# A change to a kernel

A Trainium2 kernel in Tile. Each change is traced through the code before it is run; then its result is given, and at the end why.

## The inputs

From the reference program:

~~~python
D_MODEL = 1024
BATCH = 1
SEQ = 2048
DEPTH = 1
DEC_BATCH = 8
DEC_SEQ = 16
PAST_LEN = 256
CHUNK = 64
SGU_LEN = 128
SGU_GROUPS = 8
SGU_WIDTH = 512
SGU_GDIM = SGU_WIDTH // SGU_GROUPS
N_HEADS = 8
N_KV_HEADS = 4
HEAD_DIM = 64
GROUP = N_HEADS // N_KV_HEADS
ATT_WIDTH = N_HEADS * HEAD_DIM
KV_WIDTH = N_KV_HEADS * HEAD_DIM
N_IDX_HEADS = 8
IDX_DIM = 64
TOPK_MAX = 256
Q_BLOCK = 128
RMS_EPS = 1e-6
LN_EPS = 1e-5
SPLIT_SIZES = (SGU_WIDTH, SGU_WIDTH, SGU_WIDTH,
               ATT_WIDTH, KV_WIDTH, KV_WIDTH, ATT_WIDTH,
               N_IDX_HEADS * IDX_DIM, IDX_DIM, N_IDX_HEADS,
               D_MODEL, D_MODEL)
IN_WIDTH = (3 * SGU_WIDTH + 2 * ATT_WIDTH + 2 * KV_WIDTH
            + N_IDX_HEADS * IDX_DIM + IDX_DIM + N_IDX_HEADS + 2 * D_MODEL)
kernel_name = "chunk_causal_gmlp_dsa_hybrid_step"
_first_inputs = setup_inputs
_narrow_inputs = setup_inputs
_drawn_inputs = setup_inputs
def setup_inputs(seed: int = 0) -> dict:
    key = jax.random.key(seed)
    ks = jax.random.split(key, 18)
    f32 = jnp.float32
    nrm = lambda k, s: jax.random.normal(k, s, f32)
    return {
        "x_prompt": nrm(ks[0], (BATCH, SEQ, D_MODEL)),
        "x_sample": nrm(ks[1], (DEC_BATCH, DEC_SEQ, D_MODEL)),
        "cache_k": nrm(ks[2], (DEPTH, DEC_BATCH, PAST_LEN, N_KV_HEADS, HEAD_DIM)),
        "cache_v": nrm(ks[3], (DEPTH, DEC_BATCH, PAST_LEN, N_KV_HEADS, HEAD_DIM)),
        "cache_kidx": nrm(ks[4], (DEPTH, DEC_BATCH, PAST_LEN, IDX_DIM)),
        "norm_g": 1.0 + 0.02 * nrm(ks[5], (DEPTH, D_MODEL)),
        "w_in": nrm(ks[6], (DEPTH, D_MODEL, IN_WIDTH)) * D_MODEL ** -0.5,
        "sgu_ln_g": 1.0 + 0.02 * nrm(ks[7], (DEPTH, SGU_WIDTH)),
        "sgu_ln_b": 0.02 * nrm(ks[8], (DEPTH, SGU_WIDTH)),
        "sgu_w": nrm(ks[9], (DEPTH, SGU_GROUPS, SGU_LEN, SGU_LEN)) * SGU_LEN ** -0.5,
        "sgu_b": 1.0 + 0.02 * nrm(ks[10], (DEPTH, SGU_GROUPS, SGU_LEN)),
        "w_pa": nrm(ks[11], (DEPTH, SGU_WIDTH, D_MODEL)) * SGU_WIDTH ** -0.5,
        "w_pb": nrm(ks[12], (DEPTH, ATT_WIDTH, D_MODEL)) * ATT_WIDTH ** -0.5,
        "w_out": nrm(ks[13], (DEPTH, D_MODEL, D_MODEL)) * D_MODEL ** -0.5,
        "final_g": 1.0 + 0.02 * nrm(ks[14], (D_MODEL,)),
    }
def setup_inputs(seed=0):
    import zlib
    import numpy as np
    out = dict(_first_inputs(seed))
    spreads = {}
    factors = {}
    for name, (base, spread) in spreads.items():
        noise = np.random.default_rng([zlib.crc32(name.encode()), seed]).standard_normal(out[name].shape)
        drawn = base * np.exp(spread * noise) if base else spread * noise
        out[name] = __import__('jax').numpy.asarray(drawn.astype(out[name].dtype))
    for name, factor in factors.items():
        out[name] = (out[name] * factor).astype(out[name].dtype)
    return out
def setup_inputs(seed=0):
    out = dict(_narrow_inputs(seed))
    wider = {'sgu_ln_g': 3.22, 'sgu_ln_b': 3.33, 'sgu_b': 12.0, 'final_g': 3.23}
    for name, times in wider.items():
        mean = out[name].mean()
        out[name] = (mean + times * (out[name] - mean)).astype(out[name].dtype)
    return out
def setup_inputs(seed=0):
    import zlib
    import numpy as np
    out = dict(_drawn_inputs(seed))
    spreads = {}
    factors = {}
    for name, (base, spread) in spreads.items():
        noise = np.random.default_rng([zlib.crc32(name.encode()), seed]).standard_normal(out[name].shape)
        drawn = base * np.exp(spread * noise) if base else spread * noise
        out[name] = __import__('jax').numpy.asarray(drawn.astype(out[name].dtype))
    for name, factor in factors.items():
        out[name] = (out[name] * factor).astype(out[name].dtype)
    return out
~~~

## The kernel

This version passes the check below. Parts that the changes do not touch are left out, as marked.

~~~python
from contextlib import ExitStack
import concourse.bass as bass
import concourse.tile as tile
from concourse import mybir
from concourse._compat import with_exitstack
from concourse.masks import make_identity
F32 = mybir.dt.float32
F32R = mybir.dt.float32r
BF = mybir.dt.bfloat16
I32 = mybir.dt.int32
AF = mybir.ActivationFunctionType
OP = mybir.AluOpType
AX = mybir.AxisListType
P = 128
D = 1024
KD = D // P
S = 2048
NPT = S // P
NT = NPT + 1
H = 8
KV = 4
HD = 64
DB, DS, PAST = 8, 16, 256
LS = PAST + DS
TOPK = 256
TOPK_S = LS // 4
PAD_S = TOPK - TOPK_S
BIG = float(2.0 ** 100)
TOP = 3.0e38
RMS_EPS = 1e-6
LN_EPS = 1e-5
C_U, C_V, C_ZA, C_Q, C_K, C_VV, C_ZB, C_QI, C_KI, C_WI, C_GA, C_GB = (
    0, 512, 1024, 1536, 2048, 2304, 2560, 3072, 3584, 3648, 3656, 4680)
HALVES = [[[0, 1, 2], [3, 4, 5], [6, 7, 8]], [[9, 10, 11], [12, 13, 14], [15, 16]]]
GROUPS = HALVES[0] + HALVES[1]
GROUP_OF = {t: (g, i) for g, ts in enumerate(GROUPS) for i, t in enumerate(ts)}
def widths(n):
    m = n // P
    k = -(-m // 4)
    out, at = [], 0
    for i in range(k):
        w = (m // k + (i < m % k)) * P
        out.append((at, w))
        at += w
    return out
@with_exitstack
def encoder_step(ctx: ExitStack, tc: tile.TileContext, x_prompt, x_sample, cache_k, cache_v, cache_kidx,
# ... lines 48 to 51 left out
    ST = nc.sync
    PS = nc.sync
    BGL = nc.sync
    def bcast(ap, n):
        return bass.AP(tensor=ap.tensor, offset=ap.offset, ap=[[0, P], [1, n]])
    class Pool:
        def __init__(self, name, **kw):
            self.cm = tc.tile_pool(name=name, bufs=1, reuse_waits="tile", **kw)
            self.p = self.cm.__enter__()
            self.tile = self.p.tile
        def close(self):
            self.cm.__exit__(None, None, None)
    class Banks:
        def __init__(self):
            self.pool, self.n = None, {}
        def set(self, **n):
            if self.pool:
                self.pool.close()
            self.n = n
            self.pool = Pool("ps_" + "_".join(n), space=bass.MemoryType.PSUM) if n else None
        def __call__(self, tag):
            return self.pool.tile([P, 512], F32, tag=tag, name="ps_" + tag, bufs=self.n[tag])
    bank = Banks()
    perm = ctx.enter_context(tc.tile_pool(name="perm", bufs=1))
    dram = ctx.enter_context(tc.tile_pool(name="dram", bufs=1, space=bass.MemoryType.DRAM))
    tk = Pool("tk", side="right")
    ident = perm.tile([P, P], F32, name="ident")
    make_identity(nc, ident)
    fold = perm.tile([P, HD], F32, name="fold")
    nc.vector.tensor_tensor(fold, ident[:, :HD], ident[:, HD:], op=OP.add)
    wiw = perm.tile([P, NT, H], F32, name="wiw")
    kist = perm.tile([P, S], F32R, name="kist")
    epsr = perm.tile([P, 2], F32, name="epsr")
    nc.vector.memset(epsr[:, 0:1], RMS_EPS)
    nc.vector.memset(epsr[:, 1:2], LN_EPS)
    q_s = [dram.tile([4 * P, len(g) * P], F32, name=f"q_s{i}") for i, g in enumerate(GROUPS)]
    qi_s = [dram.tile([4 * P, len(g) * P], F32, name=f"qi_s{i}") for i, g in enumerate(GROUPS)]
    ma_s = [[dram.tile([P, len(g) * P], F32, name=f"ma_s{i}_{j}") for j in range(KD)] for i, g in enumerate(GROUPS)]
    gb_s = [[dram.tile([P, len(g) * P], F32, name=f"gb_s{i}_{j}") for j in range(KD)] for i, g in enumerate(GROUPS)]
    bt_s = [[dram.tile([4, P, P], F32, name=f"bt_s{t}") for t in g] for g in GROUPS]
    zb_s = [dram.tile([P, 512], F32, name=f"zb_s{t}") for t in range(NT)]
    pen_s = [dram.tile([P, S if t < NPT else LS], BF, name=f"pen_s{t}") for t in range(NT)]
    wi_s = dram.tile([P, H], F32, name="wi_s")
    bo_s = dram.tile([P, 512], F32, name="bo_s")
    def x_rows(t):
        return x_prompt[0, t * P:(t + 1) * P, :] if t < NPT else x_sample.rearrange("b s d -> (b s) d")
    def out_rows(prompt, sample, t, pat):
        if t < NPT:
            return prompt[0, 0, t * P:(t + 1) * P].rearrange(pat) if pat else prompt[0, 0, t * P:(t + 1) * P]
        v = sample[0].rearrange("b s h d -> (b s) (h d)") if pat else sample[0].rearrange("b s d -> (b s) d")
        return v
    def load_w(pool, srcs, nk, bufs=2, tag="w", stage=1):
        width = sum(s.shape[1] for s in srcs)
        w = pool.tile([P, nk, width], F32, tag=tag + "s", name="ws", bufs=stage)
        at = 0
# ... lines 107 to 110 left out
        wh = pool.tile([P, nk, width], F32R, tag=tag + "h", name="wh", bufs=bufs)
        nc.scalar.activation(wh, w, AF.Copy)
        wl = pool.tile([P, nk, width], F32R, tag=tag + "l", name="wl", bufs=bufs)
        nc.gpsimd.tensor_tensor(wl, w, wh.bitcast(F32), op=OP.subtract)
        return wh, wl
    def mm3(out, lh, ll, rh, rl, nk, cost):
        n = 0
        for k in range(nk):
            for a, b in ((lh, rh), (lh, rl), (ll, rh)):
                nc.tensor.matmul(out, a(k), b(k), start=(n == 0), stop=(n == 3 * nk - 1))
                n += 1
            if k % 2:
                yield cost * 2 / nk
    def split_hi(dst, src):
        nc.scalar.activation(dst, src, AF.Copy)
    def split_lo(dst, src, hi, eng=None):
        (eng or nc.vector).tensor_tensor(dst, src, hi.bitcast(F32), op=OP.subtract)
    def rms_scale(pool, x, out, g):
        junk = pool.tile([P, D], BF, tag="rjunk", name="rjunk", bufs=1)
        st = pool.tile([P, 4], F32, tag="rst", name="rst", bufs=4)
        nc.scalar.activation(junk, x, AF.Square, accum_out=st[:, 0:1])
        nc.scalar.activation(st[:, 1:2], st[:, 0:1], AF.Sqrt, bias=epsr[:, 0:1], scale=1.0 / D)
        nc.vector.reciprocal(st[:, 2:3], st[:, 1:2])
        nc.vector.scalar_tensor_tensor(out, x, st[:, 2:3], g, op0=OP.mult, op1=OP.mult)
    def cols(c, n=256):
        return w_in[0][:, c:c + n]
    def normed(half, hp, pool, xbufs=3):
        gbc = pool.tile([P, D], F32, name="gbc")
        sync.dma_start(gbc, bcast(norm_g[0], D))
        hT = {}
        for j, g in enumerate(HALVES[half]):
            gid = GROUP_OF[g[0]][0]
            n = len(g) * P
            hh = hp.tile([P, KD, n], F32R, tag=f"hh{j}", name="hh")
            hl = hp.tile([P, KD, n], F32R, tag=f"hl{j}", name="hl")
            hT[gid] = (hh, hl)
            for i, t in enumerate(g):
                x = pool.tile([P, D], F32, tag="x", name="x", bufs=xbufs)
                sync.dma_start(x, x_rows(t))
                rms_scale(pool, x, x, gbc)
                for c in range(2):
                    tp = bank("tr")
                    for k in range(4):
                        nc.tensor.transpose(tp[:, k * P:(k + 1) * P], x[:, (4 * c + k) * P:(4 * c + k + 1) * P], ident)
                    tv = tp.rearrange("p (k q) -> p k q", k=4)
                    o = (slice(None), slice(4 * c, 4 * c + 4), slice(i * P, (i + 1) * P))
                    split_hi(hh[o], tv)
                    split_lo(hl[o], tv, hh[o])
        return hT
    def rows(hT, out, t, w, c0, n):
        gid, i = GROUP_OF[t]
        hh, hl = hT[gid]
        wh, wl = w
        return mm3(out, lambda k: hh[:, k, i * P:(i + 1) * P], lambda k: hl[:, k, i * P:(i + 1) * P],
                   lambda k: wh[:, k, c0:c0 + n], lambda k: wl[:, k, c0:c0 + n], KD, 24 * n / 2400)
    def feats(hT, out, gid, w, c0):
        hh, hl = hT[gid]
        wh, wl = w
        return mm3(out, lambda k: wh[:, k, c0:c0 + P], lambda k: wl[:, k, c0:c0 + P],
                   lambda k: hh[:, k, :], lambda k: hl[:, k, :], KD, 24 * hh.shape[2] / 2400)
    def phase_p1(half, hT, p1, wp):
# ... lines 172 to 175 left out
        for gid, g in zip(gids, gs):
            k2s = []
            for i, t in enumerate(g):
                kk = p1.tile([P, 584], F32, tag="kk", name="kk", bufs=3)
                for j, w in enumerate((wa, wb)):
                    pk = bank("mm")
                    yield from rows(hT, pk[:, :292], t, w, 0, 292)
                    nc.scalar.activation(kk[:, 292 * j:292 * (j + 1)], pk[:, :292], AF.Copy)
                ST.dma_start(out_rows(o_k, s_k, t, "s h d -> s (h d)"), kk[:, :256])
                ST.dma_start(out_rows(o_ki, s_ki, t, None), kk[:, 256:320])
                ST.dma_start(out_rows(o_v, s_v, t, "s h d -> s (h d)"), kk[:, 328:])
                nc.vector.tensor_scalar(wiw[:, t, :], kk[:, 320:328], float(H ** -0.5), None, op0=OP.mult)
                if t < NPT:
                    k2 = p1.tile([P, 2, HD], F32, tag="k2", name="k2", bufs=3)
                    nc.vector.tensor_copy(k2, kk[:, None, 256:320].to_broadcast([P, 2, HD]))
                    k2s.append(k2)
                else:
                    PS.dma_start(wi_s, wiw[:, t, :])
            m, c0 = len(k2s) * P, g[0] * P
            tp = bank("tr")
            for i, k2 in enumerate(k2s):
                nc.tensor.transpose(tp[:, i * P:(i + 1) * P], k2.rearrange("p a d -> p (a d)"), ident)
            split_hi(kist[:, c0:c0 + m], tp[:, :m])
            split_lo(kist[HD:, c0:c0 + m], tp[HD:, :m], kist[HD:, c0:c0 + m])
        for c, dst in ((C_QI, qi_s), (C_Q, q_s)):
            for b in range(2):
                w = load_w(wp, [cols(c + 256 * b)], KD)
                for j in range(2):
                    for gid in gids:
                        n = len(GROUPS[gid]) * P
                        pq = bank("mm")
                        yield from feats(hT, pq[:, :n], gid, w, j * P)
                        sb = p1.tile([P, 512], F32, tag="ev", name="ev", bufs=3)
                        nc.scalar.activation(sb[:, :n], pq[:, :n], AF.Copy)
                        r = (2 * b + j) * P
                        ST.dma_start(dst[gid][r:r + P, :], sb[:, :n])
    def phase_p2(half, hT, at_gates=None):
        gs = HALVES[half]
        gids = [GROUP_OF[g[0]][0] for g in gs]
        tiles = [t for g in gs for t in g]
        nt = len(tiles)
        np_ = nt - half
        wp = Pool(f"wp2_{half}")
        p2 = Pool(f"p2_{half}")
        def pairs(c, b, use):
            w = load_w(wp, [cols(c + 256 * b)], KD)
            for i in range(0, nt, 2):
                m = min(2, nt - i)
                pm = bank("mm")
                for j in range(m):
                    yield from rows(hT, pm[:, j * 256:(j + 1) * 256], tiles[i + j], w, 0, 256)
                use(pm[:, :m * 256].rearrange("p (j c) -> p j c", j=m), i, m, b * 256)
        def gelu_to(dst, at):
            def use(pm, i, m, c0):
                nc.scalar.activation(dst[:, i:i + m, at:at + 256], pm, AF.Gelu_apprx_tanh)
            return use
        def gate_b(pm, i, m, c0):
            sb = p2.tile([P, 2, 256], F32, tag="ev", name="ev", bufs=2)
            nc.scalar.activation(sb[:, :m], pm, AF.Silu)
            for j in range(m):
                ST.dma_start(zb_s[tiles[i + j]][:, c0:c0 + 256], sb[:, j])
        lgb = p2.tile([P, 2, 512], F32, name="lgb")
        sync.dma_start(lgb[:, 0], bcast(ln_g[0], 512))
        sync.dma_start(lgb[:, 1], bcast(ln_b[0], 512))
        bsg = p2.tile([P, 8], F32, name="bsg")
        sync.dma_start(bsg, sgu_b[0].rearrange("g i -> i g"))
        wst = p2.tile([P, 8, P], F32, name="wst")
        wn = p2.tile([P, 8, P], F32, tag="ug", name="wn")
# ... lines 244 to 250 left out
        if half:
            wss = p2.tile([P, 8, P], F32, name="wss")
            nc.gpsimd.memset(wss, 0.0)
            bss = p2.tile([P, 8], F32, name="bss")
# ... lines 255 to 258 left out
        vn = p2.tile([P, nt, 512], F32, name="vn")
        for b in range(2):
            yield from pairs(C_V, b, gelu_to(vn, b * 256))
        st = p2.tile([P, 16, 6], F32, name="st")
        mv = p2.tile([P, 16, 2], F32, name="mv")
# ... lines 264 to 266 left out
        rs = p2.tile([P, 2, 16], F32, name="rs")
# ... lines 268 to 276 left out
        for b in range(2):
            ug = p2.tile([P, nt, 256], F32, tag="ug", name="ug")
# ... lines 279 to 298 left out
            def gate_a(pm, i, m, c0):
                sb = p2.tile([P, 2, 256], F32, tag="ev", name="ev", bufs=2)
                nc.scalar.activation(sb[:, :m], pm, AF.Silu)
                nc.gpsimd.tensor_tensor(ug[:, i:i + m], ug[:, i:i + m], sb[:, :m], op=OP.mult)
# ... lines 303 to 305 left out
            for gid, g in zip(gids, gs):
                i0 = tiles.index(g[0])
                m = len(g)
                at_s[gid, b] = dram.tile([2 * P, m * P], F32, name=f"at_s{gid}_{b}")
                for k in range(2):
# ... lines 311 to 313 left out
                    sb = p2.tile([P, 512], F32, tag="ev", name="ev", bufs=2)
# ... lines 315 to 323 left out
        def gate(w, gid):
            n = len(GROUPS[gid]) * P
            pq = bank("mm")
            yield from feats(hT, pq[:, :n], gid, w, 0)
            sb = p3.tile([P, 384], F32, tag="ev", name="ev", bufs=2)
            nc.scalar.activation(sb[:, :n], pq[:, :n], AF.Sigmoid)
            return sb[:, :n]
        def gates_b(r):
            w = load_w(wp, [cols(C_GB + P * r, P)], KD, tag="g")
            for gid in gids:
                sb = yield from gate(w, gid)
                ST.dma_start(gb_s[gid][r], sb)
# ... lines 336 to 338 left out
        for gid in gids:
            n = len(GROUPS[gid]) * P
            hi = p3.tile([P, 4, n], F32R, name=f"ah{gid}")
            lo = p3.tile([P, 4, n], F32R, name=f"al{gid}")
            for b in range(2):
                for k in range(2):
                    st = p3.tile([P, 384], F32, tag="ast", name="ast", bufs=2)
# ... lines 346 to 365 left out
    def q_load(pool, src, t, tag, bufs=1, eng=None):
        gid, i = GROUP_OF[t]
        q = pool.tile([P, H, P], F32R, tag=tag, name=tag, bufs=bufs)
        v = src[gid].rearrange("(h d) q -> d h q", d=HD)[:, :, i * P:(i + 1) * P]
        (eng or sync).dma_start(q[:HD].bitcast(F32), v)
        (eng or sync).dma_start(q[HD:].bitcast(F32), v)
        return q
    def pair_of(pool, q, tag, bufs=1):
        hi = pool.tile([P, H, P], F32R, tag=tag, name=tag, bufs=bufs)
        split_hi(hi, q.bitcast(F32))
        split_lo(q, q.bitcast(F32), hi)
        return hi, q
    def scores(t):
        L = (t + 1) * P
        q = q_load(tk, qi_s, t, "qi", eng=BGL)
        hi, lo = pair_of(tk, q, "qih")
        s = tk.tile([P, S], F32, tag="s", name="s", bufs=2)
        for h in range(H):
            for c, n in widths(L):
                pi = bank("ix")
                nc.tensor.matmul(pi[:, :n], hi[:, h, :], kist[:, c:c + n], start=True, stop=False)
                nc.tensor.matmul(pi[:, :n], lo[:, h, :], kist[:, c:c + n], start=False, stop=True)
                r = tk.tile([P, 512], F32, tag="r", name="r", bufs=2)
                nc.scalar.activation(r[:, :n], pi[:, :n], AF.Relu, scale=HD ** -0.5)
                if h == 0:
                    nc.vector.tensor_scalar(s[:, c:c + n], r[:, :n], wiw[:, t, h:h + 1], None, op0=OP.mult)
                else:
                    nc.vector.scalar_tensor_tensor(s[:, c:c + n], r[:, :n], wiw[:, t, h:h + 1], s[:, c:c + n],
                                                   op0=OP.mult, op1=OP.add)
                yield 0.07 + n * 1.04e-3
        nc.vector.memset(s[:HD, L - HD:L], -TOP)
        return s, L
    def scores_sample(lane):
        ck = tk.tile([P, DB, 2, HD], F32, tag="qi", name="ck")
        BGL.dma_start(ck, cache_kidx[0].rearrange("b (l p) d -> p b l d", p=P))
        nk = tk.tile([P, DB, HD], F32, tag="pen", name="nk")
        BGL.dma_start(nk[:DS], s_ki[0].rearrange("b s d -> s b d"))
        gid, gi = GROUP_OF[NPT]
        q = tk.tile([P, H, P], F32, tag="qih", name="qis")
        BGL.dma_start(q[:HD], qi_s[gid].rearrange("(h d) q -> d h q", d=HD)[:, :, gi * P:(gi + 1) * P])
        q2 = tk.tile([P, DB, H, DS], F32, tag=f"junk{lane}", name="q2")
        nc.gpsimd.tensor_copy(q2[:HD].rearrange("p b h s -> p h b s"), q[:HD].rearrange("p h (b s) -> p h b s", b=DB))
        wh = tk.tile([P, DB], F32, tag="wh", name="wh")
# ... lines 409 to 411 left out
        sel = tk.tile([P, 15 * DS], F32, tag="pre", name="sel")
        nc.vector.memset(sel, 0.0)
        nc.vector.tensor_reduce(sel[:, 7 * DS:8 * DS], ident.rearrange("p (h s) -> p s h", h=H), axis=AX.X, op=OP.add)
        s = tk.tile([P, S], F32, tag="s", name="s", bufs=2)
        pa = bank("ix")
        for b in range(DB):
            tp = bank("ix")
            for l in range(2):
                nc.tensor.transpose(tp[:HD, l * P:(l + 1) * P], ck[:, b, l, :], ident)
            nc.tensor.transpose(tp[:HD, PAST:LS], nk[:DS, b, :], ident[:DS, :DS])
            kt = tk.tile([P, LS], F32, tag="r", name="kt", bufs=2)
            nc.vector.tensor_copy(kt[:HD], tp[:HD, :LS])
            pi = bank("ix")
            nc.tensor.matmul(pi[:, :LS], q2[:HD, b].rearrange("p h s -> p (h s)"), kt[:HD], start=True, stop=True)
            r = tk.tile([P, LS], F32, tag="r", name="rs", bufs=2)
            nc.scalar.activation(r, pi[:, :LS], AF.Relu, scale=HD ** -0.5)
            rw = tk.tile([P, LS], F32, tag="eq", name="rw")
            nc.vector.tensor_scalar(rw, r, wh[:, b:b + 1], None, op0=OP.mult)
            nc.tensor.matmul(pa[:, :LS], sel[:, (7 - b) * DS:(15 - b) * DS], rw, start=(b == 0), stop=(b == DB - 1))
            yield 0.5
        nc.vector.tensor_copy(s[:, :LS], pa[:, :LS])
        nc.vector.memset(s[:, LS:LS + PAD_S], TOP)
        return s, LS + PAD_S
    taken = set()
    def take(*keys):
        while taken.intersection(keys):
            yield None
        taken.update(keys)
    def select(t, lane):
        keys = ("scores",) if t < NPT else ("scores", "mask")
        yield from take(*keys)
        s, L = yield from (scores(t) if t < NPT else scores_sample(lane))
        taken.difference_update(keys)
        junk = tk.tile([P, S], BF, tag=f"junk{lane}", name="junk")
        cand = tk.tile([P, 1], I32, tag=f"bc{lane}", name="bc")
        g = tk.tile([P, 1], I32, tag=f"bg{lane}", name="bg")
        cnt = tk.tile([P, 1], F32, tag=f"bn{lane}", name="bn")
        candf = cand.bitcast(F32)
        def count(thr, op, assist):
            if assist and L > 512:
                nc.vector.tensor_scalar(junk[:, :L], s[:, :L], thr, None, op0=op)
                nc.scalar.activation(junk[:, :L], junk[:, :L], AF.Copy, accum_out=cnt)
                return 0.07 + L * 0.52e-3
            nc.vector.tensor_scalar(junk[:, :L], s[:, :L], thr, 0.0, op0=op, op1=OP.add, accum_out=cnt)
            return 0.13 + L * 1.04e-3
        yield count(0.0, OP.is_ge, False)
        nc.vector.tensor_scalar(g, cnt, TOPK - 0.5, -1.0, op0=OP.is_lt, op1=OP.mult)
        nc.vector.tensor_scalar(cand, g, 1 << 30, None, op0=OP.bitwise_xor)
        for b in range(30, -1, -1):
            yield count(candf, OP.is_ge, b % 3 != lane)
            nc.vector.tensor_scalar(g, cnt, TOPK - 0.5, float(1 << b), op0=OP.is_lt, op1=OP.mult)
            nc.vector.scalar_tensor_tensor(cand, g, (1 << b) >> 1, cand, op0=OP.bitwise_xor, op1=OP.bitwise_xor)
            yield 0.15
        yield from take("mask")
        need = tk.tile([P, 1], F32, tag=f"bd{lane}", name="bd")
        last = tk.tile([P, 4], F32, tag=f"bl{lane}", name="bl")
        yield count(candf, OP.is_le, False)
        nc.vector.tensor_scalar(need, cnt, TOPK - L + 0.5, BIG, op0=OP.add, op1=OP.mult)
        pen = tk.tile([P, S], BF, tag="pen", name="pen")
        n = L if t < NPT else LS
        carry = 0.0
        for c in range(0, n, 512):
            m = min(512, n - c)
            eq = tk.tile([P, 512], F32, tag="eq", name="eq")
            pre = tk.tile([P, 512], F32, tag="pre", name="pre")
            nc.vector.tensor_scalar(eq[:, :m], s[:, c:c + m], candf, BIG, op0=OP.is_equal, op1=OP.mult)
            nc.vector.tensor_tensor_scan(pre[:, :m], eq[:, :m], eq[:, :m], carry, op0=OP.add, op1=OP.bypass)
            carry = last[:, c // 512:c // 512 + 1]
            nc.vector.tensor_copy(carry, pre[:, m - 1:m])
            yield m * 1.5e-3
            nc.vector.scalar_tensor_tensor(eq[:, :m], pre[:, :m], need, eq[:, :m], op0=OP.is_le, op1=OP.mult)
            nc.vector.scalar_tensor_tensor(pen[:, c:c + m], junk[:, c:c + m], BIG, eq[:, :m],
                                           op0=OP.mult, op1=OP.subtract)
            yield m * 2.1e-3
        PS.dma_start(pen_s[t][:, :n], pen[:, :n])
        taken.discard("mask")
    def select_all_of(ts):
        for t in ts:
            L = (t + 1) * P
            pen = tk.tile([P, S], BF, tag="pen", name="pen")
            nc.vector.memset(pen[:, :L], 0.0)
            nc.vector.memset(pen[:HD, L - HD:L], BIG)
            PS.dma_start(pen_s[t][:, :L], pen[:, :L])
            yield 0.5
    def b_store(bp, t, b, tag="tr"):
        tp = bank(tag)
        for k in range(4):
            nc.tensor.transpose(tp[:, k * P:(k + 1) * P], b[:, k * P:(k + 1) * P], ident)
        sb = bp.tile([P, 512], F32, tag="k2", name="bt", bufs=1)
        nc.scalar.activation(sb, tp, AF.Copy)
        gid, gi = GROUP_OF[t]
        ST.dma_start(bt_s[gid][gi].rearrange("k p q -> p k q"), sb.rearrange("p (k q) -> p k q", k=4))
    def load_kv(bp, kst, vst, t):
        kf = bp.tile([P, KV, HD], F32, tag="kf", name="kf", bufs=2)
        sync.dma_start(kf, o_k[0, 0, t * P:(t + 1) * P])
        k2 = bp.tile([P, KV, 2, HD], F32, tag="k2", name="k2", bufs=1)
        nc.vector.tensor_copy(k2, kf[:, :, None, :].to_broadcast([P, KV, 2, HD]))
        tp = bank("tr")
        for n in range(KV):
            nc.tensor.transpose(tp[:, n * P:(n + 1) * P], k2[:, n].rearrange("p a d -> p (a d)"), ident)
        tv = tp.rearrange("p (n l) -> p n l", n=KV)
        o = kst[:, :, t * P:(t + 1) * P]
        split_hi(o, tv)
        split_lo(o[HD:], tv[HD:], o[HD:])
        vf = bp.tile([P, KV, HD], F32, tag="vf", name="vf", bufs=1)
        sync.dma_start(vf, o_v[0, 0, t * P:(t + 1) * P])
        split_hi(vst[:, t, :, :HD], vf)
        split_lo(vst[:, t, :, HD:], vf, vst[:, t, :, :HD], nc.gpsimd)
    class Tile:
        pass
    def attend_load(bp, t):
        T = Tile()
        T.t, T.L = t, (t + 1) * P
        T.pen = bp.tile([P, S], BF, tag="pen", name="pen", bufs=2)
        sync.dma_start(T.pen[:, :T.L], pen_s[t][:, :T.L])
        T.hi, T.lo = pair_of(bp, q_load(bp, q_s, t, "q", 2), "qh", 2)
        T.zb = bp.tile([P, 512], F32, tag="zb", name="zb", bufs=1)
        sync.dma_start(T.zb, zb_s[t])
        T.rsum = bp.tile([P, H], F32, tag="rsum", name="rsum", bufs=2)
        T.p = {}
        return T
    def attend_logits(bp, kst, T, n):
        L = T.L
        cw = widths(L)
        for h in (2 * n, 2 * n + 1):
            sx = bp.tile([P, S], F32, tag="sx", name="sx", bufs=4)
            mx = bp.tile([P, 8], F32, tag="mx", name="mx", bufs=4)
            for i, (c, w) in enumerate(cw):
                pl = bank("mm")
                nc.tensor.matmul(pl[:, :w], T.hi[:, h, :], kst[:, n, c:c + w], start=True, stop=False)
                nc.tensor.matmul(pl[:, :w], T.lo[:, h, :], kst[:, n, c:c + w], start=False, stop=True)
                nc.vector.tensor_tensor_reduce(sx[:, c:c + w], pl[:, :w], T.pen[:, c:c + w], 1.0,
                                               -TOP if i == 0 else mx[:, i - 1:i], op0=OP.subtract, op1=OP.max,
                                               accum_out=mx[:, i:i + 1])
                yield w
            nc.vector.tensor_scalar(mx[:, 7:8], mx[:, len(cw) - 1:len(cw)], -(HD ** -0.5), None, op0=OP.mult)
            nc.scalar.activation(sx[:, :L], sx[:, :L], AF.Exp, bias=mx[:, 7:8], scale=HD ** -0.5,
                                 accum_out=T.rsum[:, h:h + 1])
            T.p[h] = sx
    POOL_TURNS = (0, 2)
    turn = [0]
    def attend_values(bp, vst, pob, T, n):
        t = T.t
        po = pob[:, 256 * (n % 2):256 * (n % 2) + 256]
        def first(l0, m):
            pr = (T.p[2 * n], T.p[2 * n + 1])
            tp = bank("tr")
            tv = tp.rearrange("p (l q) -> p l q", l=2)
            for l in range(m):
                for hh in range(2):
                    nc.tensor.transpose(tv[:, l, hh * P:(hh + 1) * P], pr[hh][:, (l0 + l) * P:(l0 + l + 1) * P], ident)
            ph = bp.tile([P, 2, 256], F32R, tag="pth", name="pth", bufs=4)
            pl = bp.tile([P, 2, 256], F32R, tag="ptl", name="ptl", bufs=4)
            turn[0] += 1
            if turn[0] % 5 in POOL_TURNS:
                pf = bp.tile([P, 2, 256], F32, tag="ptf", name="ptf", bufs=2)
                nc.scalar.activation(pf[:, :m], tv[:, :m], AF.Copy)
                nc.gpsimd.tensor_scalar(ph[:, :m], pf[:, :m], 1.0, 0.0, op0=OP.mult, op1=OP.add)
                split_lo(pl[:, :m], pf[:, :m], ph[:, :m], nc.gpsimd)
            else:
                split_hi(ph[:, :m], tv[:, :m])
                split_lo(pl[:, :m], tv[:, :m], ph[:, :m])
            return ph, pl
        def second(l0, m, pair):
            for l in range(m):
                for i, pp in enumerate(pair):
                    nc.tensor.matmul(po, vst[:, l0 + l, n, :], pp[:, l, :],
                                     start=(l0 + l == 0 and i == 0), stop=(l0 + l == t and i == 1))
            if l0 + m == t + 1:
                osb = bp.tile([P, 256], F32, tag="osb", name="osb", bufs=2)
                nc.scalar.activation(osb, po, AF.Copy)
                return osb
            return None
        def finish(osb):
            fo = bank("mm")
            for hh in range(2):
                nc.tensor.matmul(fo[:, hh * HD:(hh + 1) * HD], osb[:, hh * P:(hh + 1) * P], fold, start=True, stop=True)
            if n == 0:
                T.b = bp.tile([P, 512], F32, tag="b", name="b", bufs=2)
            rinv = bp.tile([P, 2], F32, tag="rinv", name="rinv", bufs=2)
            nc.vector.reciprocal(rinv, T.rsum[:, 2 * n:2 * n + 2])
            nc.vector.tensor_tensor(T.b[:, n * P:(n + 1) * P].rearrange("p (h d) -> p h d", h=2),
                                    fo[:, :P].rearrange("p (h d) -> p h d", h=2),
                                    rinv[:, :, None].to_broadcast([P, 2, HD]), op=OP.mult)
            if n == KV - 1:
                b = T.b
                nc.gpsimd.tensor_tensor(b, b, T.zb, op=OP.mult)
                late.append((T.t, b))
        return [(l0, min(2, t + 1 - l0), first, second, finish) for l0 in range(0, t + 1, 2)]
    late = []
    def phase_b(bp, tiles):
        kst = bp.tile([P, KV, S], F32R, name="kst")
        vst = bp.tile([P, NPT, KV, P], F32R, name="vst")
        pob = bank("po")
        queue, ends = [], []
        def step():
            l0, m, second, finish, pair = queue.pop(0)
            osb = second(l0, m, pair)
            if ends:
                f, o, wait = ends[0]
                if wait:
                    ends[0] = (f, o, wait - 1)
                else:
                    ends.pop(0)
                    f(o)
            if osb is not None:
                ends.append((finish, osb, 1))
        load_kv(bp, kst, vst, tiles[0])
        nxt = attend_load(bp, tiles[0])
        values = []
        for t in tiles:
            T = nxt
            for n in range(KV):
                lg = attend_logits(bp, kst, T, n)
                total, done, at = 2.0 * T.L, 0.0, 0
                left = True
                for j, (l0, m, first, second, finish) in enumerate(values):
                    queue.append((l0, m, second, finish, first(l0, m)))
                    yield m * 0.45
                    while left and done < total * (j + 1) / len(values) * 1.5:
                        w = next(lg, None)
                        if w is None:
                            left = False
                        else:
                            done += w
                            yield w * 0.85e-3
                    if len(queue) > 2:
                        step()
                        yield m * 0.45
                for w in lg:
                    yield w * 0.85e-3
                values = attend_values(bp, vst, pob, T, n)
                if n == 1 and t + 1 < NPT:
                    load_kv(bp, kst, vst, t + 1)
                    nxt = attend_load(bp, t + 1)
                if late and n == 2:
                    b_store(bp, *late.pop(0))
        for l0, m, first, second, finish in values:
            queue.append((l0, m, second, finish, first(l0, m)))
            if len(queue) > 2:
                step()
            yield m * 0.9
        while queue:
            step()
        while ends:
            f, o, _ = ends.pop(0)
            f(o)
        for a in late:
            b_store(bp, *a)
    def attend_sample():
        tk.close()
        bp = Pool("bs", side="right")
        q = q_load(bp, q_s, NPT, "q", eng=BGL)
        qv = q.bitcast(F32).rearrange("p h (b s) -> p b h s", b=DB)
        qz = bp.tile([P, DB, 2, H, DS], F32, name="qz")
# ... lines 667 to 672 left out
        penx = bp.tile([P, DB, LS], BF, tag="penx", name="penx")
        pv = pen_s[NPT].rearrange("(b s) l -> s b l", b=DB)
        for h in range(H):
            BGL.dma_start(penx[h * DS:(h + 1) * DS], pv)
        for b in range(DB):
            kc = bp.tile([P, 3, 256], F32, tag="kc", name="kc", bufs=2)
            vc = bp.tile([P, 3, 256], F32, tag="vc", name="vc", bufs=2)
# ... lines 680 to 684 left out
            for pi in range(2):
                tp = bank("ix")
                for l in range(2):
                    nc.tensor.transpose(tp[:, l * P:(l + 1) * P], kc[:, l, pi * P:(pi + 1) * P], ident)
                nc.tensor.transpose(tp[:, PAST:LS], kc[:DS, 2, pi * P:(pi + 1) * P], ident[:DS, :DS])
                kt = bp.tile([P, LS], F32, tag="kt", name="kt", bufs=2)
                nc.scalar.activation(kt, tp[:, :LS], AF.Copy)
                kts.append(kt)
                yield 0.8
            pl = bank("ix")
            for pi in range(2):
                nc.tensor.matmul(pl[:, :LS], qz[:, b, pi].rearrange("p h s -> p (h s)"), kts[pi],
                                 start=(pi == 0), stop=(pi == 1))
            sx = bp.tile([P, LS], F32, tag="ssx", name="ssx", bufs=2)
            mx = bp.tile([P, 8], F32, tag="mx", name="mx", bufs=4)
            nc.vector.tensor_tensor_reduce(sx, pl[:, :LS], penx[:, b], 1.0, -TOP, op0=OP.subtract, op1=OP.max,
                                           accum_out=mx[:, 0:1])
            nc.vector.tensor_scalar(mx[:, 7:8], mx[:, 0:1], -(HD ** -0.5), None, op0=OP.mult)
# ... lines 703 to 709 left out
            pt = bp.tile([P, 3, P], F32, tag="spt", name="spt", bufs=2)
# ... lines 711 to 717 left out
            ob = bp.tile([P, HD], F32, tag="sob", name="sob", bufs=2)
# ... lines 719 to 725 left out
        b = bp.tile([P, 512], F32, tag="b", name="b", bufs=1)
        BGL.dma_start(b, bo_s)
        zb = bp.tile([P, 512], F32, tag="zb", name="zb", bufs=1)
        BGL.dma_start(zb, zb_s[NPT])
        nc.gpsimd.tensor_tensor(b, b, zb, op=OP.mult)
# ... lines 731 to 733 left out
    def split_w(pool, src, nk, name):
        hi = pool.tile([P, nk, 256], F32R, name=name + "h")
        lo = pool.tile([P, nk, 256], F32R, name=name + "l")
        for k in range(0, nk, 4):
            st = pool.tile([P, 4, 256], F32, tag="ws", name="ws", bufs=2)
            sync.dma_start(st, src[k * P:(k + 4) * P].rearrange("(k p) c -> p k c", p=P))
            split_hi(hi[:, k:k + 4], st)
            split_lo(lo[:, k:k + 4], st, hi[:, k:k + 4], nc.gpsimd)
        return hi, lo
    def phase_c(cp, wb):
        fg = cp.tile([P, D], F32, name="fg")
        sync.dma_start(fg, bcast(final_g, D))
        def merged(gid):
            n = len(GROUPS[gid]) * P
            bh = cp.tile([P, 4, n], F32R, tag="bh", name="bh")
            bl = cp.tile([P, 4, n], F32R, tag="bl", name="bl")
            for i in range(len(GROUPS[gid])):
                st = cp.tile([P, 4, P], F32, tag="bst", name="bst", bufs=2)
# ... lines 752 to 755 left out
            mh = cp.tile([P, KD, n], F32R, tag="mh", name="mh", bufs=2)
            ml = cp.tile([P, KD, n], F32R, tag="ml", name="ml", bufs=2)
            for db in range(KD):
                w = wb[db // 2]
                j = (db % 2) * P
                ma = cp.tile([P, 384], F32, tag="ma", name="ma", bufs=2)
                sync.dma_start(ma[:, :n], ma_s[gid][db])
                sg = cp.tile([P, 384], F32, tag="sg", name="sg", bufs=2)
# ... lines 764 to 772 left out
        def out(gid, m):
            mh, ml = m
            for i, t in enumerate(GROUPS[gid]):
                x = cp.tile([P, D], F32, tag="x", name="x", bufs=2)
# ... lines 777 to 794 left out
    def chain(*gens):
        for g in gens:
            yield from g
    def lanes(*gens):
        live = [[0.0, i, g] for i, g in enumerate(gens)]
# ... lines 800 to 811 left out
    def weave(main, back, rate):
        due = 0.0
        for c in main:
            due += c * rate
            while due > 0.0 and back is not None:
                try:
                    due -= next(back)
                except StopIteration:
                    back = None
        return back
    def drain(back):
        for _ in back or ():
            pass
    hp = Pool("hp")
    wp = Pool("wp1")
    bank.set(mm=4, tr=2, ix=2)
# ... lines 828 to 845 left out
    bank.set(mm=3, tr=3, po=1, ix=1)
    bp = Pool("bp")
    cw, wb = [], []
    def merge_weights():
        cw.append(Pool("cw", side="right"))
        for c in range(4):
            wb.append(split_w(cw[0], w_pb[0][:, 256 * c:256 * c + 256], 4, f"wb{c}"))
            yield 1.0
    drain(weave(phase_b(bp, range(NPT)), chain(attend_sample(), merge_weights()), 0.3))
    bp.close()
    bank.set(mm=4)
# ... lines 857 to 861 left out
_INS = ['x_prompt', 'x_sample', 'cache_k', 'cache_v', 'cache_kidx', 'norm_g', 'w_in', 'sgu_ln_g', 'sgu_ln_b',
        'sgu_w', 'sgu_b', 'w_pa', 'w_pb', 'w_out', 'final_g']
_OUTS = [((1, 2048, 1024), 'float32'), ((8, 16, 1024), 'float32'), ((1, 1, 2048, 4, 64), 'float32'),
         ((1, 1, 2048, 4, 64), 'float32'), ((1, 1, 2048, 64), 'float32'), ((1, 8, 16, 4, 64), 'float32'),
         ((1, 8, 16, 4, 64), 'float32'), ((1, 8, 16, 64), 'float32'), ((1, 8, 16, 512), 'float32')]
def kernel(**inputs):
# ... lines 868 to 874 left out
    for name in _INS:
        a = _np.ascontiguousarray(inputs[name])
        arrays[f"in_{name}_dram"] = a
        args.append(nc.dram_tensor(f"in_{name}_dram", a.shape, _mybir.dt.from_np(a.dtype), kind="ExternalInput").ap())
    for i, (shape, dtype) in enumerate(_OUTS):
        dt = _mybir.dt.from_np(_np.dtype(dtype))
        args.append(nc.dram_tensor(f"out_{i}_dram", shape, dt, kind="ExternalOutput").ap())
# ... lines 882 to 886 left out
~~~

## The check

Each version is built for the chip and then run in the instruction-level simulator with its race detector on. The run must end, and the outputs must be finite and agree with the reference within bounds. A version can fail by a data race, a semaphore race, a deadlock, NaN or inf, wrong values, a read of memory that it has not written, or a refusal by the build. The simulator fills memory that was never written with NaN and refuses most reads of bytes that still belong to an earlier tile. Tile gives a tile its slot at its first write; tiles of one tag take their slots in the order in which the code first writes them, while other ready work may be reordered; a deadlock over slots is found when the kernel is built. The race detector takes semaphore waits and drains, with what follows from them, as order. Queue order serves between TensorE's matmuls and transposes, except in the row-tile case below; on another engine it does not order a compute instruction's write after an earlier compute instruction's read, whatever the distance. It also counts as data races, when nothing orders them, two engines on one PSUM bank and 32-partition quadrant, reads included; two matmuls from different row tiles of one tiling mode into one bank and quadrant; and two Pool instructions in which different Q7 cores both read or both write the same 16 partitions, the cores being counted from each operand's start partition. A wait on an engine's compute instruction covers its earlier compute instructions. Most reads of SBUF or PSUM bytes last written under another tensor's name are refused, padding included.

## Change 1, to the kernel above

~~~diff
--- before.py
+++ after.py
@@ -517,6 +517,9 @@
         sync.dma_start(vf, o_v[0, 0, t * P:(t + 1) * P])
         split_hi(vst[:, t, :, :HD], vf)
         split_lo(vst[:, t, :, HD:], vf, vst[:, t, :, :HD], nc.gpsimd)
+    def heads_at_once(t):
+        m = 4 if t < 4 else 2 if t < 8 else 1
+        return [tuple(range(n, n + m)) for n in range(0, KV, m)]
     class Tile:
         pass
     def attend_load(bp, t):
@@ -530,23 +533,26 @@
         T.rsum = bp.tile([P, H], F32, tag="rsum", name="rsum", bufs=2)
         T.p = {}
         return T
-    def attend_logits(bp, kst, T, n):
+    def attend_logits(bp, kst, T, ns):
         L = T.L
         cw = widths(L)
-        for h in (2 * n, 2 * n + 1):
-            sx = bp.tile([P, S], F32, tag="sx", name="sx", bufs=4)
-            mx = bp.tile([P, 8], F32, tag="mx", name="mx", bufs=4)
+        per = S // L if L <= S // 2 else 1
+        per = min(per, 4, 2 * len(ns))
+        for j, h in enumerate(h for n in ns for h in (2 * n, 2 * n + 1)):
+            if j % per == 0:
+                room = bp.tile([P, S], F32, tag="sx", name="sx", bufs=4)
+            sx = room[:, (j % per) * L:(j % per + 1) * L]
+            mx = bp.tile([P, 8], F32, tag="mx", name="mx", bufs=8)
             for i, (c, w) in enumerate(cw):
                 pl = bank("mm")
-                nc.tensor.matmul(pl[:, :w], T.hi[:, h, :], kst[:, n, c:c + w], start=True, stop=False)
-                nc.tensor.matmul(pl[:, :w], T.lo[:, h, :], kst[:, n, c:c + w], start=False, stop=True)
+                nc.tensor.matmul(pl[:, :w], T.hi[:, h, :], kst[:, h // 2, c:c + w], start=True, stop=False)
+                nc.tensor.matmul(pl[:, :w], T.lo[:, h, :], kst[:, h // 2, c:c + w], start=False, stop=True)
                 nc.vector.tensor_tensor_reduce(sx[:, c:c + w], pl[:, :w], T.pen[:, c:c + w], 1.0,
                                                -TOP if i == 0 else mx[:, i - 1:i], op0=OP.subtract, op1=OP.max,
                                                accum_out=mx[:, i:i + 1])
                 yield w
             nc.vector.tensor_scalar(mx[:, 7:8], mx[:, len(cw) - 1:len(cw)], -(HD ** -0.5), None, op0=OP.mult)
-            nc.scalar.activation(sx[:, :L], sx[:, :L], AF.Exp, bias=mx[:, 7:8], scale=HD ** -0.5,
-                                 accum_out=T.rsum[:, h:h + 1])
+            nc.scalar.activation(sx, sx, AF.Exp, bias=mx[:, 7:8], scale=HD ** -0.5, accum_out=T.rsum[:, h:h + 1])
             T.p[h] = sx
     POOL_TURNS = (0, 2)
     turn = [0]
@@ -616,36 +622,38 @@
                     f(o)
             if osb is not None:
                 ends.append((finish, osb, 1))
-        load_kv(bp, kst, vst, tiles[0])
-        nxt = attend_load(bp, tiles[0])
-        values = []
-        for t in tiles:
-            T = nxt
-            for n in range(KV):
-                lg = attend_logits(bp, kst, T, n)
-                total, done, at = 2.0 * T.L, 0.0, 0
-                left = True
-                for j, (l0, m, first, second, finish) in enumerate(values):
-                    queue.append((l0, m, second, finish, first(l0, m)))
+        def load(t):
+            load_kv(bp, kst, vst, t)
+            return attend_load(bp, t)
+        T, nxt, values = None, load(tiles[0]), []
+        units = [(t, ns) for t in tiles for ns in heads_at_once(t)]
+        for at, (t, ns) in enumerate(units):
+            if T is None or T.t != t:
+                T = nxt
+            ahead = min(1, KV // len(ns) - 1)
+            if t + 1 < NPT and ns[0] // len(ns) == ahead:
+                nxt = load(t + 1)
+            lg = attend_logits(bp, kst, T, ns)
+            total, done = 2.0 * T.L * len(ns), 0.0
+            left = True
+            for j, (l0, m, first, second, finish) in enumerate(values):
+                queue.append((l0, m, second, finish, first(l0, m)))
+                yield m * 0.45
+                while left and done < total * (j + 1) / len(values) * 1.5:
+                    w = next(lg, None)
+                    if w is None:
+                        left = False
+                    else:
+                        done += w
+                        yield w * 0.85e-3
+                if len(queue) > 2:
+                    step()
                     yield m * 0.45
-                    while left and done < total * (j + 1) / len(values) * 1.5:
-                        w = next(lg, None)
-                        if w is None:
-                            left = False
-                        else:
-                            done += w
-                            yield w * 0.85e-3
-                    if len(queue) > 2:
-                        step()
-                        yield m * 0.45
-                for w in lg:
-                    yield w * 0.85e-3
-                values = attend_values(bp, vst, pob, T, n)
-                if n == 1 and t + 1 < NPT:
-                    load_kv(bp, kst, vst, t + 1)
-                    nxt = attend_load(bp, t + 1)
-                if late and n == 2:
-                    b_store(bp, *late.pop(0))
+            for w in lg:
+                yield w * 0.85e-3
+            values = [v for n in ns for v in attend_values(bp, vst, pob, T, n)]
+            if late and ns[0] // len(ns) == KV // len(ns) // 2:
+                b_store(bp, *late.pop(0))
         for l0, m, first, second, finish in values:
             queue.append((l0, m, second, finish, first(l0, m)))
             if len(queue) > 2:
~~~

### Trace

1. The hunks, in order.
 - `heads_at_once(t)`: new. It gives one unit of 4 KV heads for t<4, two units of 2 for t<8, and four of 1 after that.
 - `attend_logits`: takes `ns`. It packs `per` heads into one `sx` room (tag bufs=4), raises `mx` to bufs=8 and indexes `kst[:, h // 2]`.
 - `phase_b`: one loop over `units`. `load(t + 1)` moves to the head of a unit, `values` concatenates the heads of a unit, and `b_store` is popped when `ns[0] // len(ns) == KV // len(ns) // 2`.
 - Tags under the new timing: `mm` (3 banks), `tr` (3), `po` (1), `sx`, `mx`, `rsum` (2), `osb` (2), `b` (2), `zb` (1), `rinv` (2), `pth`/`ptl` (4).

2. Do the rooms fit?
 - t=0: L=128, per=min(16,4,8)=4, so 8 heads take 2 rooms of 512 columns.
 - t=3: L=512, per=4, two full rooms of 2048 columns.
 - t=4: L=640, per=3, 4 heads take rooms of 3+1 (1920 columns).
 - t=7: L=1024, per=2, two rooms. t=8: per=1, two rooms.
 - Every unit takes 2 of 4 slots, so unit u+1 reuses those of u-1. All of u-1's `first` calls come before u+1's logits. In bounds, and every column read was written by the reduce.

3. Is the right tile state used? `T = nxt` runs before `nxt = load(t + 1)`, and the generator receives `T` as an argument. For t<4 `ahead`=0, otherwise 1, so each t loads t+1 once. `load_kv` writes columns t+1, while the logits read up to t. `h // 2` equals the old `n`. `mx` grows by 4×32 = 128 bytes per partition; that growth is small, and part of the full sum sits in left-out lines. Values and space close.

4. When do `finish` calls run? Number the entries of `values` globally, with (t+2)//2 per KV head: t0 0–3, t1 4–7, t2 8–15, t3 16–23, t4 24–35, t5 36–47, t6 48–63, t7 64–79, t8 80–99. `if len(queue) > 2: step()` puts step k just after first(k+2). `ends[0]` spends one step lowering its wait and runs on the next, so two finishes are at least two steps apart.
 - t0 ends at entries 0,1,2,3; their finishes run at steps 2,4,6,8.
 - t1: 10,12,14,16. t2: 18,20,22,24. t3: 26,28,30,32. t4: 34,36,38,40.
 - t5 ends at 38,41,44,47; steps 42,44,46,49. t6: 53,57,61,65.
 - t7 ends at 67,71,75,79; steps 69,73,77,81.

5. When is `b_store` issued? Unit t=3 covers steps 6–13. T0 enters `late` at step 8 and is popped at that unit's end. For t=4..7 the test is `ns[0] // 2 == 1`, one pop per t at the end of the second unit.
 - Unit (4,23), steps 22–27: pops T1.
 - (5,23), steps 34–39: pops T2, although T3 is already waiting.
 - (6,23), steps 46–53: T3. (7,23), steps 62–69: T4.
 - At t=8 the index must be 2, so T5 is popped at the end of (8,2).

6. What waits on that pop? `b` has bufs=2, so `b`(T7) takes the slot of `b`(T5). That slot is free only after the transposes of `b_store`(T5). `finish` for (7, n=0) runs at step 69, before the pop. Its `tensor_tensor` into `T.b` is the first write of `b`(T7), so it waits on later code. Such a wait is harmless if the later work can be pulled forward, so earlier cases come first.

7. Earlier cases.
 - `b`(T5): wanted at step 42, released by `b_store`(T3) at the end of (6,23). Meanwhile `fo` at 42, 44 and 46 can hold all three `mm` banks. `b_store`(T3) follows first(55) in `tr` order. Entries 48–55 need only the logits of (6,01), all written before `fo` at step 44. The three `mm` banks do not block it, so it resolves.
 - `b`(T6): wanted at step 53, released by `b_store`(T4) at the end of (7,23). `fo` at 53, 57 and 61 hold the banks. first(71) needs the logits of (7,01), issued by step 59, while one bank still circulates. It resolves too.

8. `b`(T7) in detail. Unit (8,0) handles entries 72–79, steps 70–77. Unit (8,1) handles 80–84, steps 78–82. Unit (8,2) handles 85–89, steps 83–87, and then pops `b_store`(T5).
 - `fo` for (7, n=0), (7, n=1) and (7, n=2) come at steps 69, 73 and 77. Each is `fo = bank("mm")` and is released only when its multiplication into `T.b` has read it.
 - All three multiplications write `b`(T7), which has no slot. The three `fo` tiles therefore occupy all of `bank.set(mm=3, ...)`.
 - The (8, n=1) logits are issued in unit (8,1), after step 77. Their `pl = bank("mm")` comes after the third `fo` in tag order and cannot get a bank.
 - first(85)–first(89) transpose `T.p[2]` and `T.p[3]` of T8. These are the exponentials of the (8, n=1) logits.
 - `b_store`(T5) takes `tp = bank("tr")`, whose first write must follow that of first(89).

9. Can reordering break it? Could T8 n=1 logits take a bank ahead of the third `fo`? No: tiles of one tag are first written in code order. Could `b_store`(T5) transpose before first(85)? The same rule on `tr` forbids it. Could `b`(T7) use the other slot? That slot holds `b`(T6), whose `b_store` is popped later still, at (9,2). The cycle is: `fo` banks → `b`(T7) → `b_store`(T5) → first(89) → exp of (8, n=1) → an `mm` bank.

10. Does the old placement escape? There, one pop at n==2 of every t started with T0 at (2,2), so T5 was popped at (7,2), the very unit whose entries 68–71 contain step 69. The pop followed first(71), which needs (7, n=1) logits issued before `fo` at step 69. Grouping moved the first pop to t=3 and left every later one a whole t late, which agrees with the passing version.

11. Other places. `rsum`(T2) waits on the reciprocal for (0, n=3), which needs a `rinv` slot freed by finish (0, n=1). That finish is at step 4, ahead of any T3 logits, so it closes. `zb` bufs=1 waits only on the previous tile's multiplication. `attend_sample` is partly left out, but it uses its own pool and bank `ix`, and the cycle does not involve it.

12. Ranking: no data fault stands out. The cycle of steps 8 and 9 is made of slot counts and code order, holds on any schedule and is met when the kernel is built. The forecast is a deadlock over slots around t=7 and t=8.

Verdict before the run: it deadlocks (chance of passing: 6 in 100).

### Result

The version deadlocked.

~~~text
DeadlockException: Deadlock detected!
Tile kf_19433 (needed by I-19434, InstDMACopy from kernel.py::506) is waiting for a slot of tag 'kf' (without tag= or offset=, a tile's tag is its name) of pool 'bp' (bufs=2); all of that tag's slots are held by kf_18451, kf_18921.
Tile rinv_17949 (needed by I-17950, InstReciprocal from kernel.py::598) is waiting for a slot of tag 'rinv' (without tag= or offset=, a tile's tag is its name) of pool 'bp' (bufs=2); all of that tag's slots are held by rinv_17744, rinv_17862.
Tile b_17743 (needed by I-17746, InstTensorTensor from kernel.py::599) is waiting for a slot of tag 'b' (without tag= or offset=, a tile's tag is its name) of pool 'bp' (bufs=2); all of that tag's slots are held by b_16971, b_17284.
Tile zb_17534 (needed by I-17535, InstDMACopy from kernel.py::532) is waiting for a slot of tag 'zb' (without tag= or offset=, a tile's tag is its name) of pool 'bp' (bufs=1); all of that tag's slots are held by zb_17067.
Tile pen_18466 (needed by I-18467, InstDMACopy from kernel.py::529) is waiting for a slot of tag 'pen' (without tag= or offset=, a tile's tag is its name) of pool 'bp' (bufs=2); all of that tag's slots are held by pen_17526, pen_17967.
Tile q_18468 (needed by I-18469, InstDMACopy from kernel.py::370) is waiting for a slot of tag 'q' (without tag= or offset=, a tile's tag is its name) of pool 'bp' (bufs=2); all of that tag's slots are held by q_17528, q_17969.
Tile ps_mm_18002 (needed by I-18003, InstMatmult from kernel.py::548) is waiting for a slot of tag 'mm' of pool 'ps_mm_tr_po_ix' (bufs=3); all of that tag's slots are held by ps_mm_17740, ps_mm_17859, ps_mm_17946.
If the tiles on a line above must be live at the same time, raise bufs= for their tag or give some of them another tag.
  line 890, in kernel: with _tile.TileContext(nc, schedule_with_timeline_sim=True) as tc:
~~~

## Trying a fix

Steps 8 and 9 found it: `b_17743` is `b`(T7), shut out by `b_16971` (T5) and `b_17284` (T6). The `fo` banks 17740, 17859 and 17946 starve `ps_mm_18002`, so `b_store`(T5) never comes. The late `b_store` condition is the fault; the grouping can stay.

~~~diff
--- before.py
+++ after.py
@@ -653,5 +653,5 @@
                 yield w * 0.85e-3
             values = [v for n in ns for v in attend_values(bp, vst, pob, T, n)]
-            if late and ns[0] // len(ns) == KV // len(ns) // 2:
+            if late:
                 b_store(bp, *late.pop(0))
         for l0, m, first, second, finish in values:
~~~

Each finished tile is now stored at the end of its unit. T5 finishes at step 49 and is stored after step 53, before `b`(T7) is wanted at 69; T6 is stored after 69, before `b`(T8) at 86. Earlier pairs also close. No buffer grows. The remaining risk is the moved `tr` and `k2` turns, or a fault in later tiles or left-out lines that the deadlock hid; the forward waits on `osb` and `rsum` reach only finishes that precede these stores. Chance of passing: 84 in 100.

The patched version passed the check.

The run confirms that popping `late` at the end of every unit closes the cycle; the patched version was not run on a chip. It cures the fault and keeps the grouping and the packed rooms, giving up only the fixed turn of `b_store`. "reach only finishes that precede these stores" is false: `osb` of entry 17 waits for step 22, after T1's store behind step 21. That store does not depend on it.

## Why change 1 failed

The check gives the deciding rule: tiles of one tag are first written in code order, so a slot wait is harmless only while nothing ahead of the releasing call on its tags needs that slot. Before the change T5's store came at (7,2), behind logits issued before the `fo` of step 69, so the wait could resolve. The message's `rinv`, `zb`, `pen`, `q` and `kf` lines follow from the same cycle.

On a chip. The build stops while the instructions are being ordered, so no program exists and nothing reaches a chip.

The trace in hindsight. The forecast was right. Steps 8 and 9 decided it, with steps 4 and 5 supplying the count; the finish steps 69, 73 and 77, the pop of T5 at (8,2) and the earlier pop at (7,2) all recount. The result also bears out step 7, since `b`(T5) and `b`(T6) did receive slots. In step 11 the remark that `attend_sample` stays out of the cycle rests partly on left-out lines; the message lists none of its tiles, and the patched version passed with `attend_sample` unchanged.

To carry over. When a software pipeline's loop is regrouped into larger units, recount for each tag when the releasing call is issued against the next first write. Check whether tiles waiting on that write can fill a bank tag that the releasing call's predecessors need.
